# A change to a kernel

A Trainium2 kernel in raw Bass. Each change is traced through the code before it is run; then its result is given, and at the end why.

## The inputs

From the reference program:

~~~python
D_MODEL = 1024
BATCH = 1
SEQ = 1024
DEPTH = 2
GRID_W = 64
CTX_LEN = 256
F32 = jnp.float32
ALPHA = (2.0 * DEPTH) ** 0.25
BETA = (8.0 * DEPTH) ** -0.25
LN_EPS = 1e-5
NORM_EPS = 1e-6
NEG = -1e30
GLA_HEADS = 4
GLA_DK = 64
GLA_DV = 128
GLA_RANK = 16
GLA_TAU = 16.0
GLA_CHUNK = 64
NA_HEADS = 8
NA_DH = 64
NA_KH = 8
NA_KW = 16
ML_HEADS = 4
ML_DQK = 64
ML_DV = 128
ML_CHUNK = 64
SW_HEADS = 8
SW_KV_HEADS = 2
SW_DH = 64
SW_WINDOW = 128
SW_BLOCK = 128
ROPE_BASE = 10000.0
GLA_W = GLA_HEADS * GLA_DV
NA_W = NA_HEADS * NA_DH
ML_W = ML_HEADS * ML_DV
SW_W = SW_HEADS * SW_DH
EVEN_SPLITS = (GLA_HEADS * GLA_DK, GLA_HEADS * GLA_DK, GLA_W, GLA_W, 2 * GLA_RANK, NA_W, NA_W, NA_W, NA_W)
ODD_SPLITS = (ML_HEADS * ML_DQK, ML_HEADS * ML_DQK, ML_W, ML_W, 4 * ML_HEADS, SW_W, SW_KV_HEADS * SW_DH, SW_KV_HEADS * SW_DH, SW_W)
EVEN_IN = sum(EVEN_SPLITS)
ODD_IN = sum(ODD_SPLITS)
EVEN_OUT = GLA_W + NA_W
ODD_OUT = ML_W + SW_W
N_EVEN = (DEPTH + 1) // 2
N_ODD = DEPTH // 2
def setup_inputs(seed: int = 0) -> dict:
    key = jax.random.key(seed)
    ks = jax.random.split(key, 20)
    def nrm(k, shape, scale):
        return jax.random.normal(k, shape, F32) * scale
    ml_base = jnp.stack([jnp.full((ML_HEADS,), -1.0, F32), jnp.linspace(3.0, 6.0, ML_HEADS, dtype=F32)])
    return {
        'x': nrm(ks[0], (BATCH, SEQ, D_MODEL), 1.0),
        'c': nrm(ks[1], (BATCH, D_MODEL), 1.0),
        'ctx': nrm(ks[2], (BATCH, CTX_LEN, D_MODEL), 1.0),
        'c_ctx': nrm(ks[3], (D_MODEL,), 1.0),
        'w_ada': nrm(ks[4], (DEPTH, D_MODEL, 3 * D_MODEL), 0.5 * D_MODEL ** -0.5),
        'b_ada': nrm(ks[5], (DEPTH, 3 * D_MODEL), 0.02),
        'ln_g': 1.0 + nrm(ks[6], (DEPTH, D_MODEL), 0.02),
        'ln_b': nrm(ks[7], (DEPTH, D_MODEL), 0.02),
        'w_in_even': nrm(ks[8], (N_EVEN, D_MODEL, EVEN_IN), D_MODEL ** -0.5),
        'w_out_even': nrm(ks[9], (N_EVEN, EVEN_OUT, D_MODEL), BETA * EVEN_OUT ** -0.5),
        'gla_gate_w': nrm(ks[10], (N_EVEN, 2, GLA_RANK, GLA_HEADS * GLA_DK), GLA_RANK ** -0.5),
        'gla_gate_b': 2.0 + nrm(ks[11], (N_EVEN, 2, GLA_HEADS * GLA_DK), 0.1),
        'gla_norm_g': 1.0 + nrm(ks[12], (N_EVEN, GLA_W), 0.02),
        'na_rpb': nrm(ks[13], (N_EVEN, NA_HEADS, 2 * NA_KH - 1, 2 * NA_KW - 1), 0.1),
        'w_in_odd': nrm(ks[14], (N_ODD, D_MODEL, ODD_IN), D_MODEL ** -0.5),
        'w_out_odd': nrm(ks[15], (N_ODD, ODD_OUT, D_MODEL), BETA * ODD_OUT ** -0.5),
        'ml_gate_b': ml_base[None, None] + nrm(ks[16], (N_ODD, 2, 2, ML_HEADS), 0.1),
        'ml_norm_g': 1.0 + nrm(ks[17], (N_ODD, ML_W), 0.02),
        'sw_sink': nrm(ks[18], (N_ODD, SW_HEADS), 0.5),
    }
def setup_inputs(seed=0):
    import zlib
    import numpy as np
    out = dict(_drawn_inputs(seed))
    spreads = {}
    factors = {'ctx': 3.936,
     'c_ctx': 3.433,
     'b_ada': 6.716,
     'gla_gate_w': 4.282,
     'gla_gate_b': 8.0,
     'gla_norm_g': 38.57,
     'na_rpb': 64.0,
     'ml_norm_g': 60.042,
     'sw_sink': 64.0}
    for name, (base, spread) in spreads.items():
        noise = np.random.default_rng([zlib.crc32(name.encode()), seed]).standard_normal(out[name].shape)
        drawn = base * np.exp(spread * noise) if base else spread * noise
        out[name] = jnp.asarray(drawn.astype(out[name].dtype))
    for name, factor in factors.items():
        out[name] = (out[name] * factor).astype(out[name].dtype)
    return out
~~~

## The kernel

This version passes the check below. Parts that the changes do not touch are left out, as marked.

~~~python
from collections import namedtuple
from contextlib import ExitStack
import numpy as np
import concourse.bass as bass
from concourse import mybir
ALU = mybir.AluOpType
ACT = mybir.ActivationFunctionType
AX_X = mybir.AxisListType.X
F32 = mybir.dt.float32
P = 128
D = 1024
KT = D // P
LAT = 1024
CTX = 256
T = CTX + LAT
NT = T // P
CT = CTX // P
DEPTH = 2
# ... lines 19 to 25 left out
DH = 64
# ... lines 27 to 29 left out
BOX_R, BOX_C = 8, 16
# ... lines 31 to 44 left out
VG = 8 * 3 + CT
GATE_ROWS = 64
WBUFS = 5
CHUNKS_ALL = [(0, CTX), (CTX, 512), (CTX + 512, 512)]
# ... lines 49 to 103 left out
N_UNITS = (len(units_even(0)), len(units_odd(0)))
def early_gate(l, f):
    return l == 1 and f >= 4
def unit_of(uid):
    return (units_even if uid[1] == 0 else units_odd)(uid[2])[uid[3]]
# ... lines 109 to 206 left out
def turn_groups(unit):
    items = [(h, o, w) for h in range(2) for o, w, _ in unit.chunks]
    return [items[x:x + 4] for x in range(0, len(items), 4)]
# ... lines 210 to 219 left out
        turns = [("ptrans", *named(x), g) for g in range(len(turn_groups(named(x)[1])))] if 0 <= x < n else []
# ... lines 221 to 232 left out
    out, at = [], 0
    for j in range(4):
        last = j == 3
        to = len(steps) if last else (j + 1) * per - l
        weave = interleave if l else alternate
        out += weave([s for step in steps[at:to] for s in step], fills[j])
        at = to
# ... lines 240 to 325 left out
        for m, at in places.items():
# ... lines 327 to 329 left out
        after = gs[n + 1] if n + 1 < len(gs) else following
# ... lines 331 to 340 left out
def between(products, extra):
    ends = [i + 1 for i, s in enumerate(products)
            if s[0] != "mm" and (i + 1 == len(products) or products[i + 1][0] == "mm")
            or s[0] == "mm" and s[7] == 3 and (i + 1 == len(products) or products[i + 1][0] == "mm")]
    out, at, used = [], 0, 0
    for n, e in enumerate(ends):
        out += products[at:e]
        at = e
# ... lines 349 to 355 left out
def cut_after(steps, n):
    at = [i for i, x in enumerate(steps) if x[0] == "pair"][n]
# ... lines 358 to 368 left out
def moved(steps):
    out = [s for s in steps if s[0] != "gap"]
    names = [name_of(s) for s in out]
    for name, by in MOVED:
        at = names.index(name)
        names.insert(at + by, names.pop(at))
        out.insert(at + by, out.pop(at))
    return out
def make_schedule():
    s, depth = [("setup",)], 0
# ... lines 379 to 383 left out
    s += [("early_copy",)] + project(("lr",), "lr", CHUNKS_ALL)
# ... lines 385 to 388 left out
    gates = [project(("gate", 0, f), "gate", [c]) for f in range(8) for c in CHUNKS_ALL]
    fills = [between(qkv("na", j + 1), ada(1, range(8 * j, 8 * j + 8))) + [("vgather", j + 1)] for j in range(3)]
    fills.append(sum(gates[9:18], []))
    s += attention(0, fills, [sum(gates[3 * j:3 * j + 3], []) for j in range(3)])
    s += gates[18] + weight_sums(0, 0) + gates[19] + weight_sums(0, 1) + gates[21] + gates[22] + token_sums(0, 0)
    s += gates[20] + gates[23] + [("banks", 6)]
    s += with_sums(fast_projection(0, 0), [(0, weight_sums(0, 2)), (1, weight_sums(0, 3)), (2, token_sums(0, 1))])
    s += [("blend",)] + pace(paced(0, 0, 4.0, 2.6, 3.5, 1.3, 1.0), fast_projection(0, 1))
    gates = [[(kind, t0, n, Slot(), stage) for kind in ("gates", "gates_sum")]
             for (t0, n), stage in ((c, Slot()) for c in CHUNKS_ALL)]
    q, k, v = project(("ml", 0, "q"), "q", CHUNKS_LAT), project(("ml", 0, "k"), "k", CHUNKS_ALL), values("ml", 0)
    ready = [gates[0][0]] + k[:4] + [gates[0][1]] + v[:8]
    ready += [gates[1][0]] + q[:4] + [gates[1][1]] + k[4:8] + v[8:16]
    rest = [gates[2][0], q[4], gates[2][1]] + q[5:] + [("rows", 1)] + k[8:] + v[16:] + [("rows_exp",)]
# ... lines 403 to 416 left out
    at = third.index(next(x for x in third if x[0] == "pair" and x[2] == 6))
# ... lines 418 to 430 left out
    for (j, i), x in places + [((3, 6), token_sums(1, 0)[:2]), ((3, 7), token_sums(1, 0)[2:])]:
        at = last.index(("top", ("att", 1, j, i), unit_of(("att", 1, j, i)), 1)) + 1
# ... lines 433 to 441 left out
    for n, st in enumerate(s):
        if st[0] == "pair":
            last_use[st[4]] = n
    for n, st in enumerate(s):
# ... lines 446 to 460 left out
        at = {"mm": 5, "ada": 3, "ada_turn": 3, "lin_turn": 2, "rows_turn": 2, "gate0": 2, "gate_sums": 2, "gates": 3, "gates_sum": 3, "fast": 5, "pair": 4}.get(st[0])
        if at is not None and st[at] is not None:
            fresh, slot = st[at] not in banks, st[at]
            st[at] = banks.setdefault(st[at], len(banks))
            if fresh:
# ... lines 466 to 470 left out
                if st[0] == "pair":
                    in_use[b] = last_use[slot]
            elif st[0] == "pair":
                BANK_TURN[BANK_OF[st[at]]] = n
        if st[0] in ("mm", "rope"):
            staged = st[2] == "gate" or (st[2] in ("rq", "kk") and st[3] >= CTX)
            st[6] = stages.setdefault(st[6], len(stages)) if staged else None
        if st[0] in ("gates", "gates_sum"):
            st[4] = stages.setdefault(st[4], len(stages))
        if st[0] == "pair" and st[5] is not None:
# ... lines 481 to 487 left out
LAST_PRODUCT = {s[1]: s for s in SCHEDULE if s[0] == "mm" and s[2] != "lr"}
FIRST = [("ada", 0, _f) for _s in SCHEDULE if _s[0] == "ada" and _s[3] is None for _f in _s[2]]
PLAN = [("gla", 0, "q"), ("gla", 0, "k")]
for _s in SCHEDULE:
    for _k in ([("ada", _s[1], _f) for _f in _s[2]] if _s[0] == "ada" else [_s[1]] if _s[0] == "mm" else
               list(TILE_PAIRS[_s[1]]) if _s[0] == "tile_sum" and _s[2] == 0 else
               [("out", _s[1], 2 * _s[3] + (_s[4] == 4), _s[2])] if _s[0] == "fast" and _s[4] in (1, 4) else []):
# ... lines 495 to 497 left out
LAST_CHUNK = {s[1]: s[3] for s in SCHEDULE if s[0] == "mm"}
RESID = []
for _s in SCHEDULE:
    if _s[0] == "fast" and _s[4] == 1:
        RESID += [(_s[1], 2 * _s[3] + x, FAST[_s[1]][_s[2]][0], 2 * FAST[_s[1]][_s[2]][1]) for x in range(2)]
    elif _s[0] == "mm" and _s[2] == "out" and _s[7] == 0:
        RESID.append((_s[1][1], _s[1][2], _s[3], _s[4]))
RESID_AT = {x[:3]: i for i, x in enumerate(RESID)}
STAGED = {s[6]: s for s in SCHEDULE if s[0] == "mm" and s[7] == 0 and s[6] is not None}
LAST_STAGES = [sorted([s[6] for s in SCHEDULE[:[x[:2] for x in SCHEDULE].index(("fast", l))]
                       if s[0] == "mm" and s[7] == 0 and s[6] is not None]
                      + [s[5] for s in SCHEDULE[:[x[:2] for x in SCHEDULE].index(("fast", l))]
                         if s[0] == "pair" and s[3] == 0 and s[5] is not None])[-2:] for l in range(DEPTH)]
# ... lines 511 to 515 left out
def readers(pair):
    if pair[0] in ("gla", "ml"):
        return [("lin_pe", pair[0] == "ml", pair[1]), ("lin_dve", pair[0] == "ml", pair[1])]
    return [("att_pe", int(pair[0] == "sw"), pair[1])]
# ... lines 520 to 523 left out
def before(uid, n=1):
    _, l, j, i = uid
    i += j * N_UNITS[l] - n
    return None if i < 0 else ("att", l, i // N_UNITS[l], i % N_UNITS[l])
def number(uid):
    return uid[2] * N_UNITS[uid[1]] + uid[3]
def turn_banks():
    out, newest = {}, {}
    for s in SCHEDULE:
        if s[0] == "ptrans":
# ... lines 534 to 537 left out
def turned_by(uid, hh):
    return max(g for g, group in enumerate(turn_groups(unit_of(uid))) for item in group if item[0] == hh)
class Counts:
    def __init__(self, known, sems):
        self.known, self.sems, self.now, self.new = known, sems, {}, {}
    def up(self, name, *keys, by=1):
        self.now[name] = self.now.get(name, 0) + by
        for key in keys:
            assert key not in self.new, key
            self.new[key] = (name, self.now[name])
        return self.sems[name], by
    def at(self, key):
        name, value = self.known[key] if self.known is not None else ("vector_done", 1)
        return self.sems[name], value
    def last(self, name):
        return self.sems[name], self.now[name]
class Queue:
    def __init__(self, engine):
        self.engine, self.met = engine, {}
    def wait_ge(self, sem, value):
# ... lines 558 to 564 stand in the diff
           "first_spilled2", "first_spilled3", "stored1", "stored2", "stored3"] + [f"x_loaded{k}" for k in range(KT)] + [f"weight_loaded{i}" for i in range(WBUFS)])
def build(nc, a, known):
    with ExitStack() as stack:
        def sb(name, shape):
            return stack.enter_context(nc.sbuf_tensor(name, shape, F32))
        def bank(name, n=1):
            return stack.enter_context(nc.psum_tensor(name, [P, n * 512], F32))
        sems = {n: stack.enter_context(nc.semaphore(n)) for n in SEMS}
        c = Counts(known, sems)
        at, up = c.at, c.up
# ... lines 575 to 577 left out
        pair = sb("pair", [P, 2, 2 * T + VG * P])
# ... lines 579 to 591 left out
        stat = sb("stat", [P, 4, 8])
# ... lines 593 to 599 left out
        AV = TP[1][:, 0:P]
# ... lines 601 to 609 left out
        def pq(slot):
            return pair[:, slot, 0:T]
        def pk(slot):
            return pair[:, slot, T:2 * T]
        def pv(slot):
            return pair[:, slot, 2 * T:2 * T + NT * 2 * VW].rearrange("p (t h w) -> p t h w", t=NT, h=2)
        def pg(slot):
            return pair[:, slot, 2 * T:].rearrange("p (c n) -> p c n", n=P)
        def value_tiles(kind, t0):
            w, t = WEIGHT_AT[kind], t0 // P
            step = 1 if w % WBUFS < (w + 1) % WBUFS else -1
            return pv(pair_slot(kind)[0])[:, t:t + 2, ::step, 0:P]
# ... lines 622 to 625 left out
        def prob(uid, hh):
            buffers = (work[:, 0:1280], work[:, 1280:2560], pk(0) if uid[1] else kvT[:, :])
            return buffers[number(uid) % 3][:, hh * 640:(hh + 1) * 640]
        prob_t = [work[:, 2560 + x * 1408:2560 + (x + 1) * 1408] for x in range(2)]
# ... lines 630 to 661 left out
        def wait_bank(pe, u):
# ... lines 663 to 665 left out
            if isinstance(former, tuple):
                pe.wait_ge(*at(("softmax_dve", ("att", former[1], 3, N_UNITS[former[1]] - 1))))
            else:
                pe.wait_ge(*at(("proj_free", former)))
        def lin(at, n=2):
# ... lines 671 to 708 left out
        def by_heads(q, name):
            w = P if q["l"] else CHUNK
            o = w * q["d"][0]
            return const(name)[:, o:o + 2 * w].unsqueeze(1).broadcast_to([P, 2, 2 * w])
# ... lines 713 to 730 left out
        def raw_tile(l, f):
# ... lines 732 to 735 left out
            return pair[:, slot, o:o + D]
# ... lines 737 to 739 left out
        def token_part(m, k):
# ... lines 741 to 743 left out
            if m == 4 and k == 2:
                ap, k = pair[:, 1, 2 * T + VG * P - HALF:], 0
# ... lines 746 to 754 left out
        def rotated_queries(j):
            return pair[:, 0, 2 * T - CTX:3 * T - CTX] if j == 1 else pq(j % 2)
# ... lines 757 to 759 left out
        def token_sum(l, ps, m):
# ... lines 761 to 766 left out
            elif ps == 0:
                ap = (pair[:, 0, 4 * D:5 * D], pair[:, 1, 4 * D:5 * D], kvT[:, 0:D])[x]
# ... lines 769 to 785 left out
        first_at = ([yT[:, :, :].rearrange("p k t -> p (k t)")[:, x * D:(x + 1) * D] for x in range(8)]
                    + [work[:, x * D:(x + 1) * D] for x in range(4)]
                    + [pair[:, 1, x * D:(x + 1) * D] for x in range(4)])
# ... lines 789 to 804 left out
        def step_before(q, first=0, by=1):
            n = q["p"] * (NT - first) + q["i"] - first - by
# ... lines 807 to 811 left out
        def _(engine):
            sp = Queue(engine)
            for name, dst, src in (("cols", cols[:, :], a["cols"]), ("ident", consts[:, 0:P], a["consts"][:, 0:P])):
                nc.sync.dma_start(dst, src).then_inc(*up(f"{name}_loaded", ("loaded", name), by=16))
            sent = [0, 0]
            def load_weights(upto):
                while sent[0] < min(upto, len(PLAN)):
                    n = sent[0]
                    if n >= WBUFS:
                        sp.wait_ge(*at(("weight_used", n - WBUFS)))
                    nc.sync.dma_start(weights[:, n % WBUFS, :, :], a["weights"][n]).then_inc(
                        *up(f"weight_loaded{n % WBUFS}", ("weight", n), by=16))
                    sent[0] += 1
            def load_residuals(upto, layer):
                while sent[1] < min(upto, len(RESID)) and RESID[sent[1]][0] == layer:
                    (l, f, t0, n), i = RESID[sent[1]], sent[1]
                    if i >= 4:
                        sp.wait_ge(*at(("resid_used", i - 4)))
                    if f == 0 and t0 == (CTX if l else 0):
                        sp.wait_ge(*at(("att_pe", l, 3)))
                        sp.wait_ge(*at(("y_turned", l, 7)))
                        if l:
                            for ci in range(len(NORMS[0])):
                                sp.wait_ge(*at(("first_spill", ci)))
                                sp.wait_ge(*at(("spill", ci)))
                    src = a["x1T"] if l else a["xT"]
                    nc.sync.dma_start(x_stage[i % 4][:, 0:n], src[f, :, t0:t0 + n]).then_inc(
                        *up(f"residual_loaded{i % 4}", ("resid", i), by=16))
                    sent[1] += 1
            def load_raw(l, tiles_of):
                for f in tiles_of:
                    second = f == 4 if l and f // 2 == 2 else f % 2
                    nc.sync.dma_start(raw_tile(l, f).rearrange("p (k n) -> p k n", k=KT),
                                 a["weights"][WEIGHT_AT[("out", l, f, 0)]]).then_inc(
                        *up(f"raw_loaded{f // 2}", *([("raw", l, f // 2)] if second else []), by=16))
            def load_step(q):
                p, i = q["p"], q["i"]
                former, b = step_before(q, 0, 3), (p * NT + i) % 3
                if former and former[2] == NT - 1:
                    sp.wait_ge(*at(("scale_done", *former)))
                for d in range(2) if former and former[2] < NT - 1 else ():
                    sp.wait_ge(*at(("state", *former, 1, d)))
                if former and former[2] >= CT:
                    sp.wait_ge(*at(("attend_done", *former)))
                for x, (d, t) in enumerate(zip(q["d"], q["t"])):
                    rows, xs = slice(32 * d + 2 * p, 32 * d + 2 * p + 2), slice(t * P, (t + 1) * P)
                    if q["wanted"]:
                        nc.sync.dma_start(weigh(q).rearrange("p (h x n) -> p h x n", h=2, x=2)[:, :, x, :],
                                     a["rows"][rows, 0, xs].unsqueeze(0).broadcast_to([P, 2, P])).then_inc(
                            *up(f"exponents_loaded{b}", *([("exponents", p, i)] if x else []), by=16))
                    for h in range(2):
# ... lines 863 to 883 stand in the diff
                    sp.wait_ge(*at(("v_stored", j, t0)))
                for r in readers(prev) if prev else []:
                    sp.wait_ge(*at(r))
                for x in range(24):
                    src = value_chunk(j, x)
                    nr, nc_ = src.shape[0], src.shape[1]
                    nc.sync.dma_start(pg(slot)[0:nr * nc_, x, :], src).then_inc(*up(f"values_loaded{j % 2}", by=16))
                nc.sync.dma_start(pg(slot)[:, 24:26, :], a["values"][j, 0:CTX, :].rearrange("(t p) n -> p t n", p=P)).then_inc(
                    *up(f"values_loaded{j % 2}", ("filled", "na", j, "v"), by=16))
            def load_bias(j, hh):
                if j >= 1:
                    sp.wait_ge(*at(("softmax_dve", ("att", 0, j - 1, 7))))
                nc.sync.dma_start(tables[:, hh * BIAS:(hh + 1) * BIAS], a["bias"][2 * j + hh]).then_inc(
                    *up(f"bias_loaded{hh}", ("bias", j, hh), by=16))
            def load_x(k):
                if k < KT:
                    nc.sync.dma_start(hT[:, k, :], a["xT"][k]).then_inc(*up(f"x_loaded{k}", ("x", k), by=16))
            for g in range(4):
                for n in range(4 * g, 4 * g + 4):
                    nc.sync.dma_start(first_weights(n), a["weights"][len(PLAN) + n]).then_inc(
                        *up(f"first_loaded{g}", *([("first", g)] if n % 4 == 3 else []), by=16))
# ... lines 905 to 908 left out
            nc.sync.dma_start(vstage[:, 0, 0:256], a["lr_w"]).then_inc(*up("lr_loaded", ("lr_loaded",), by=16))
            for name, dst, src in (("gate_w", gate_w[:, :], a["gate_w"]),
                                   ("consts", consts[:, P:CONST_W], a["consts"][:, P:CONST_W])):
                nc.sync.dma_start(dst, src).then_inc(*up("constants_loaded", ("loaded", name), by=16))
            load_weights(WBUFS)
            for s in SCHEDULE:
                if s[0] == "ada" and s[3] is not None:
                    load_weights(WEIGHT_AT[("ada", s[1], s[2][0])] + WBUFS)
                if s[0] == "mm" and s[7] == 0:
                    if s[2] == "out":
                        load_residuals(RESID_AT[(s[1][1], s[1][2], s[3])] + 3, s[1][1])
                if s[0] == "mm" and LAST_PRODUCT.get(s[1]) == s:
                    load_weights(WEIGHT_AT[s[1]] + WBUFS + (s[1][2:] == ("v0",)))
                if s[0] == "fast" and s[4] == 1:
                    load_residuals(RESID_AT[(s[1], 2 * s[3] + 1, FAST[s[1]][s[2]][0])] + 3, s[1])
                if s[0] == "pair" and s[2] == 3 and s[3]:
                    load_weights(WEIGHT_AT[TILE_PAIRS[s[1]][1]] + WBUFS)
                if s[0] == "fast" and s[4] in (2, 4):
                    load_weights(WEIGHT_AT[("out", s[1], 2 * s[3] + (s[4] == 4), s[2])] + WBUFS)
                if s[0] == "scores" and s[1] == ("att", 0, 3, 4):
                    sp.wait_ge(*at(("att_pe", 0, 2)))
                    load_raw(0, range(4))
                if s[0] == "mm" and s[1] == ("gate", 0, 6) and s[7] == 0 and s[3] == 0:
                    sp.wait_ge(*at(("att_pe", 0, 3)))
                    load_raw(0, range(4, 8))
                if s[0] == "scores" and s[1] == ("att", 1, 1, 0):
                    sp.wait_ge(*at(("lin_pe", True, 1)))
                    sp.wait_ge(*at(("lin_dve", True, 1)))
                    load_raw(1, (0, 1, 2, 3, 5, 6))
                if s[0] == "scores" and s[1] == ("att", 1, 2, 2):
                    sp.wait_ge(*at(("att_pe", 1, 1)))
                    load_raw(1, (4,))
                if s[0] == "scores" and s[1] == ("att", 1, 3, 4):
                    sp.wait_ge(*at(("att_pe", 1, 2)))
                    load_raw(1, range(7, 8))
                if s[0] == "rows_store":
                    sp.wait_ge(*at(("rows_dve",)))
                    sp.wait_ge(*at(("rows_act",)))
                    nc.sync.dma_start(a["rows"][:, :, :], rows2).then_inc(*up("rows_stored", ("rows_stored",), by=16))
                    sp.wait_ge(*at(("rows_stored",)))
                if s[0] == "ml_load":
# ... lines 950 to 959 stand in the diff
                    load_bias(s[1][2] + 1, s[1][3] - 8)
                if s[0] == "next" and s[2] % 2:
                    ci, f = s[1:]
                    t0, n = NORMS[0][ci]
                    sp.wait_ge(*at(("x_after", 0, ci, f)))
                    nc.sync.dma_start(a["x1T"][f - 1:f + 1, :, t0:t0 + n].rearrange("k p n -> p k n"),
                                 yT[:, f - 1:f + 1, t0:t0 + n]).then_inc(
                        *up(f"first_spilled{ci}" if f == 1 else f"spilled{ci}",
                            *([("first_spill", ci)] if f == 1 else [("spill", ci)] if f == KT - 1 else []), by=16))
                if s[0] == "scale" and s[1] and s[3] % 2:
                    _, ci, f = s[1:]
                    t0, n = NORMS[1][ci]
                    for g in (f - 1, f):
                        sp.wait_ge(*at(("x_after", 1, ci, g)))
                    nc.sync.dma_start(a["out"][f - 1:f + 1, :, t0 - CTX:t0 - CTX + n].rearrange("k p n -> p k n"),
                                 yT[:, f - 1:f + 1, t0:t0 + n]).then_inc(
                        *up(f"stored{ci}", *([("stored", ci)] if f == KT - 1 else []), by=16))
                if s[0] == "centre" and s[1:] == (0, 0, 0):
                    sp.wait_ge(*at(("softmax_dve", ("att", 0, 3, 7))))
                    nc.sync.dma_start(tables[:, 0:TABLES_W], a["tables"]).then_inc(*up("tables_loaded", ("tables",), by=16))
            for ci in range(len(NORMS[0])):
                sp.wait_ge(*at(("first_spill", ci)))
                sp.wait_ge(*at(("spill", ci)))
            for ci in range(1, 4):
                sp.wait_ge(*at(("stored", ci)))
        @block.tensor
        def _(engine):
            pe = Queue(engine)
            def done(ins, *keys):
                ins.then_inc(*up("tensor_done", *keys))
# ... lines 990 to 992 left out
            def s_setup():
# ... lines 994 to 1034 left out
            def s_fast(l, ps, g, m, u):
# ... lines 1036 to 1060 left out
                done(last, ("fast", l, ps, g, m),
# ... lines 1062 to 1067 left out
            def s_mm(kind, dest, t0, n, u, stage, part):
                w = WEIGHT_AT.get(kind)
                src = yT if dest == "out" else hT
                if part == 0:
                    pe.wait_ge(*at(("lr_loaded",) if dest == "lr" else ("weight", w)))
# ... lines 1073 to 1123 left out
            def s_pair(g, m, part, u, stage):
# ... lines 1125 to 1155 left out
                if part:
                    used = {4: 1, 3: 0}.get(m)
                    done(last, ("pair", g, m), *([("weight_used", WEIGHT_AT[TILE_PAIRS[g][used]])] if used is not None else []))
            def s_gates(t0, n, u, stage):
# ... lines 1160 to 1168 left out
            def s_gates_sum(t0, n, u, stage):
# ... lines 1170 to 1173 left out
            def s_scores(uid, unit):
# ... lines 1175 to 1185 left out
                if before(uid):
                    pe.wait_ge(*at(("softmax_dve", before(uid))))
# ... lines 1188 to 1205 left out
            def s_ptrans(uid, unit, g):
# ... lines 1207 to 1209 left out
                if g == 1 and before(uid, 2):
                    pe.wait_ge(*at(("att_out", before(uid, 2))))
# ... lines 1212 to 1218 left out
            def s_pv(uid, unit):
                _, l, j, i = uid
                vals = kvV[:, :, :] if l else pg(att_slot(l, j))
                if l == 0 and i == 0:
                    pe.wait_ge(*at(("filled", "na", j, "v")))
                if before(uid):
                    pe.wait_ge(*at(("att_out", before(uid))))
                for g in range(len(turn_groups(unit))):
                    pe.wait_ge(*at(("pt", uid, g)))
                if number(uid) + 1 < 4 * N_UNITS[l] and len(turn_groups(unit_of(before(uid, -1)))) > 1:
                    pe.wait_ge(*at(("pt", before(uid, -1), 1)))
                nch = len(unit.chunks)
                for x, (o, w, place) in enumerate(unit.chunks):
                    for hh in range(2):
                        rows, at_col = slice(hh * DH, (hh + 1) * DH), (hh * nch + x) * P
                        last = nc.tensor.matmul(AV[rows, :], vals[0:w, place, rows],
                                                prob_t[i % 2][0:w, at_col:at_col + P], start=(x == 0),
                                                stop=(x == nch - 1))
                done(last, ("pv", uid), *([("att_pe", l, j)] if i == N_UNITS[l] - 1 else []))
# ... lines 1238 to 1313 left out
                        last = nc.tensor.matmul(out_of(1, h, x), buf(q, "at")[:, o:o + P], pv(lin_slot(1, p))[:, t, h, 0:VW],
                                                start=False, stop=True, skip_group_check=True)
# ... lines 1316 to 1350 left out
                            last = nc.tensor.matmul(out_of(l, h, x)[r, :], buf(q, "at")[r, o:o + CHUNK],
                                                    pv(lin_slot(l, p))[r, t, h, 0:P], start=False,
                                                    stop=False, skip_group_check=True)
# ... lines 1354 to 1419 left out
        def _(engine):
            dve = Queue(engine)
            V = nc.vector
            def link(ins, *keys):
                ins.then_inc(*up("vector_done", *keys))
                dve.wait_ge(*c.last("vector_done"))
            def s_setup():
# ... lines 1427 to 1442 left out
            def s_ada_turn(l, fs, u):
# ... lines 1444 to 1451 left out
                if fs[0] >= 16:
                    gates = mods[:, l, fs[0]:fs[0] + 4, :]
# ... lines 1454 to 1460 left out
            def s_mm(kind, dest, t0, n, u, stage, part):
# ... lines 1462 to 1522 left out
            def s_fast(l, ps, g, m, u):
# ... lines 1524 to 1540 left out
                if m != 1 and m != 5:
                    dve.wait_ge(*at(("fast", l, ps, g, m)))
# ... lines 1543 to 1590 left out
            def s_pair(g, m, part, u, stage):
# ... lines 1592 to 1596 left out
                dve.wait_ge(*at(("pair", g, m)))
# ... lines 1598 to 1656 left out
            def s_top(uid, unit, hh):
# ... lines 1658 to 1661 left out
                if before(uid, 3):
                    dve.wait_ge(*at(("turned", before(uid, 3), turned_by(before(uid, 3), hh))))
# ... lines 1664 to 1671 left out
            def s_recip(uid, unit):
# ... lines 1673 to 1676 left out
                if before(uid, 4):
                    dve.wait_ge(*at(("sums_kept", before(uid, 4))))
                link(V.reciprocal(st[:, 6:8], st[:, 2:4]), ("recip", uid))
            def s_ptrans(uid, unit, g):
                _, l, j, i = uid
                if g % 2:
                    dve.wait_ge(*at(("turned", uid, g)))
                    if before(uid, 2):
                        dve.wait_ge(*at(("pv", before(uid, 2))))
                    n = len(turn_groups(unit)[g]) * P
                    link(V.tensor_copy(prob_t[i % 2][:, 512 * g:512 * g + n], TP[1][:, 0:n]), ("pt", uid, g))
            def s_pv(uid, unit):
                _, l, j, i = uid
                dve.wait_ge(*at(("pv", uid)))
                dve.wait_ge(*at(("sums_gated" if l else "sums_loaded", uid)))
                at_col = 2 * len(unit.chunks) * P
                sums, y = prob_t[i % 2][:, at_col:at_col + P], AV
                if unit.box is not None:
                    sums, y = (x.rearrange("p (r c) -> p r c", c=BOX_C) for x in (sums, y))
                link(V.tensor_tensor(unit_tokens(yT[:, 4 + j, :], unit), y, sums, ALU.mult), ("att_out", uid),
                     *([("y_turned", l, 4 + j)] if i == N_UNITS[l] - 1 else []))
# ... lines 1698 to 1710 left out
                link(V.tensor_scalar(last_sums[:, 2 * d + p, lo:lo + m], ends, 1.0 / GLA_TAU, None, ALU.mult), ("sums", x))
# ... lines 1712 to 1733 left out
                link(V.tensor_tensor(two(buf(q, "at")), attended(), two(weigh(q)), ALU.mult), ("attend_done", 1, p, i))
# ... lines 1735 to 1786 left out
                link(V.tensor_tensor(two(buf(q, "at")), of_two(2), by_heads(q, "mask"), ALU.mult), ("attend_done", l, p, i))
# ... lines 1788 to 1806 left out
            def s_lin_out(q):
# ... lines 1808 to 1817 left out
                sums = osum[i % 2].rearrange("p (h x n) -> p h x n", h=2, x=2)
# ... lines 1819 to 1848 left out
            def s_rows(part):
# ... lines 1850 to 1865 left out
                chunks, back = slice(lo // P, hi // P), slice(hi - 1, lo - 1 if lo else None, -1)
                link(V.memset(R[4][:, lo:hi], 1.0))
                link(V.memset(C[4][f, chunks, 0], 0.0))
                link(V.memset(C[4][b, chunks, P - 1], 0.0))
# ... lines 1870 to 1888 left out
                m = rowm[:, :].unsqueeze(2).broadcast_to([GATE_ROWS, n, P])
                link(V.tensor_tensor(rows2[:, 1, :].rearrange("p (c n) -> p c n", n=P), uc, m, ALU.add))
                for r, e in ((f, P - 1), (b, 0)):
                    ul = uc[r, :, e:e + 1].broadcast_to([32, n, P])
                    link(V.tensor_tensor(C[6][r, :, :], C[0][r, :, :], ul, ALU.add), *([("rows_dve",)] if e == 0 else []))
            def s_centre(l, ci, f):
# ... lines 1895 to 1898 left out
                if tail(l, ci):
                    if f % 2 == 0:
                        h = hT[:, f:f + 2, t0:t0 + n]
                        link(V.tensor_tensor(h, h, mean_neg[:, 0:n].unsqueeze(1).broadcast_to([P, 2, n]), ALU.add),
# ... lines 1903 to 1917 left out
            def s_scale(l, ci, f):
                t0, n = NORMS[l][ci]
                dve.wait_ge(*at(("rstd", l, ci)))
                if tail(l, ci):
                    if f % 2 == 0:
                        h = hT[:, f:f + 2, t0:t0 + n]
                        link(V.tensor_tensor(h, h, rstd[:, 0:n].unsqueeze(1).broadcast_to([P, 2, n]), ALU.mult),
# ... lines 1925 to 1935 left out
            def s_blend():
                scale, shift = mods[:, 1, 8:16, :], mods[:, 1, 0:8, :]
                g, b = (col(x, 0, KT).unsqueeze(2).broadcast_to([P, KT, 2]) for x in ("ln_g", "ln_b"))
# ... lines 1939 to 1946 left out
            part = {"setup": s_setup, "ada": s_ada, "ada_turn": s_ada_turn,
                    "modulate": s_modulate, "mm": s_mm, "fast": s_fast, "wsum": s_wsum, "tsum": s_tsum,
                    "pair": s_pair, "token_last": s_token_last, "quarter_gated": s_quarter_gated, "quarter_turned": s_quarter_turned,
                    "rope": s_rope, "top": s_top, "recip": s_recip, "ptrans": s_ptrans, "pv": s_pv,
# ... lines 1951 to 1958 left out
        def _(engine):
            act = Queue(engine)
            def link(ins, *keys):
                ins.then_inc(*up("scalar_done", *keys))
# ... lines 1963 to 1965 left out
            def s_setup():
# ... lines 1967 to 1969 left out
            def s_gates(t0, n, u, stage):
# ... lines 1971 to 1973 left out
            def s_gates_sum(t0, n, u, stage):
# ... lines 1975 to 1982 left out
            def s_early_copy():
# ... lines 1984 to 1993 left out
            def s_mm(kind, dest, t0, n, u, stage, part):
# ... lines 1995 to 2019 left out
                elif dest == "v":
# ... lines 2021 to 2025 left out
                    nc.scalar.dma_start(a["values"][kind[1], t0:t0 + n, :].rearrange("(t p) n -> p t n", p=P), tiles_of).then_inc(
                        *up(f"values_stored{ci}", ("v_stored", kind[1], t0), by=16))
# ... lines 2028 to 2044 left out
            def s_pair(g, m, part, u, stage):
# ... lines 2046 to 2048 left out
                if m == 1:
                    act.wait_ge(*at(("pair", g, 1)))
# ... lines 2051 to 2059 left out
                if kind[0] == "sw":
                    act.wait_ge(*at(("pair", g, 2)))
# ... lines 2062 to 2066 left out
                elif m == 2:
                    act.wait_ge(*at(("pair", g, 2)))
# ... lines 2069 to 2075 left out
            def s_fast(l, ps, g, m, u):
# ... lines 2077 to 2079 left out
                act.wait_ge(*at(("fast", l, ps, g, m)))
# ... lines 2081 to 2086 left out
                run(partial(0 if m == 1 else 1, n), PJ[BANK_OF[u]][:, 0:n], ACT.Copy,
                    [("first_kept" if m == 1 else "fifth_kept", l, ps, g)])
            def s_exp(uid, unit):
                _, l, j, i = uid
                st, (_, n) = stat[:, number(uid) % 4, :], unit_cols(unit)
                for hh in range(2):
                    act.wait_ge(*at(("softmax_max", uid, hh)))
                    if l:
                        run(st[:, 4 + hh:5 + hh], col("sink", j + 4 * hh), ACT.Exp, bias=st[:, hh:hh + 1])
                    pr = prob(uid, hh)[:, 0:n]
# ... lines 2097 to 2102 stand in the diff
                if before(uid, 2):
# ... lines 2104 to 2109 stand in the diff
                    act.wait_ge(*at(("g", x - 2)))
                n = CHUNKS_ALL[GATE_UNITS[x][0]][1]
                na = gate_temp[x % 2][:, 0:n]
                run(na, gate_bank(x, u), ACT.Abs)
                run(na, na, ACT.Exp, scale=-1.0)
                run(na, na, ACT.Ln, [("gate_log", x)], bias=col("one", 0))
            def s_lin_scale(q):
                l, p, i = q["l"], q["p"], q["i"]
                for d, t in zip(q["d"], q["t"]):
                    act.wait_ge(*at(("sums", gate_unit(t, d, p))))
# ... lines 2120 to 2197 left out
            def s_scale(l, ci, f):
                t0, n = NORMS[l][ci]
                act.wait_ge(*at(("scaled", l, ci, f)))
                if l == 0:
                    parts = [(1, 0, CTX), (0, CTX, n)] if t0 == 0 else [(0, t0, t0 + n)]
                    for w, lo, hi in parts:
                        run(hT[:, f, lo:hi], yT[:, f, lo:hi], ACT.Identity,
                            ([("h1_made", ci, f)] + ([("h1", ci)] if f == KT - 1 else [])) if w == 0 else [],
                            scale=blend[:, 0, f, w:w + 1], bias=blend[:, 1, f, w:w + 1])
                    return
                if tail(l, ci) and f >= TAIL_ACT:
                    return
# ... lines 2210 to 2216 stand in the diff
            for s in SCHEDULE:
                if s[0] in part:
                    part[s[0]](*s[1:])
        @block.gpsimd
        def _(engine):
            pool = Queue(engine)
            def s_ptrans(uid, unit, g):
                if uid[1] and g == len(turn_groups(unit)) - 1:
                    _, l, j, i = uid
                    t0 = max(x[0] for x in CHUNKS_LAT if x[0] <= unit.t * P)
                    pool.wait_ge(*at(("sums_loaded", uid)))
                    pool.wait_ge(*at(("gate_early", 4 + j, t0)))
                    at_col = 2 * len(unit.chunks) * P
                    sums = prob_t[i % 2][:, at_col:at_col + P]
                    nc.gpsimd.tensor_tensor(sums, sums, unit_tokens(yT[:, 4 + j, :], unit), ALU.mult).then_inc(
                        *up("pool_done", ("sums_gated", uid)))
            def linked(ins, *keys):
                ins.then_inc(*up("pool_done", *keys))
                pool.wait_ge(*c.last("pool_done"))
# ... lines 2236 to 2245 left out
            def s_tile_sum(g, x):
                one, two = tile_of(g, 0), tile_of(g, 1)
                a11, a12, a21, a22 = one[:, 0:4], one[:, 4:8], two[:, 0:4], two[:, 4:8]
                if x == 0:
                    pool.wait_ge(*at(("weight", WEIGHT_AT[TILE_PAIRS[g][1]])))
                    if g:
                        pool.wait_ge(*at(("pair", g - 1, 5)))
# ... lines 2253 to 2258 left out
                elif x == 2:
                    if g:
                        pool.wait_ge(*at(("pair", g - 1, 6)))
                    linked(nc.gpsimd.tensor_tensor(sum_two, sum_one, a11, ALU.subtract), ("tile_sum", g, 2))
                else:
                    pool.wait_ge(*at(("pair", g, 2)))
# ... lines 2265 to 2273 left out
            part = {"ptrans": s_ptrans, "tile_sum": s_tile_sum, "token_parts": s_token_parts,
# ... lines 2275 to 2279 left out
def constants():
# ... lines 2281 to 2283 left out
    parts = {
        "ident": np.eye(P), "ones": np.ones((P, P)),
        "reset": np.broadcast_to(np.arange(512) % CHUNK > 0, (P, 512)) * 1.0,
# ... lines 2287 to 2295 left out
def layer1_tables(w_odd):
# ... lines 2297 to 2302 left out
    nf = DH // 4
    freqs = (np.float32(10000.0) ** (-np.arange(nf, dtype=np.float32) / np.float32(nf))).astype(np.float32)
    pos = np.arange(LAT)
    for r in range(P):
        where = (pos // GRID_W if r % DH < DH // 2 else pos % GRID_W).astype(np.float32)
# ... lines 2308 to 2311 left out
def weight_tiles(w):
    we, wo_e, wod, wo_o, wa = w["w_in_even"][0], w["w_out_even"][0], w["w_in_odd"][0], w["w_out_odd"][0], w["w_ada"]
    order = np.concatenate([np.r_[j * DH:(j + 1) * DH, (4 + j) * DH:(5 + j) * DH] for j in range(4)])
# ... lines 2315 to 2317 left out
        for to, fr in starts:
# ... lines 2319 to 2362 left out
def layouts(w):
# ... lines 2364 to 2371 left out
    put("sink", np.broadcast_to(w["sw_sink"].reshape(1, 8), (P, 8)))
# ... lines 2373 to 2390 left out
def declare(nc, arrays):
# ... lines 2392 to 2394 left out
    a["sums"] = nc.dram_tensor("sums", (DEPTH, 4 * max(N_UNITS), 2, P), F32, kind="Internal").ap()
    a["rows"] = nc.dram_tensor("rows", (GATE_ROWS, 2, T), F32, kind="Internal").ap()
# ... lines 2397 to 2409 left out
~~~

## The check

Each version is built for the chip and then run in the instruction-level simulator with its race detector on. The run must end, and the outputs must be finite and agree with the reference within bounds. A version can fail by a data race, a semaphore race, a deadlock, NaN or inf, wrong values, a read of memory that it has not written, or a refusal by the build. The simulator fills memory that was never written with NaN and refuses most reads of bytes that still belong to an earlier tile. The race detector takes semaphore waits and drains, with what follows from them, as order. Queue order serves between TensorE's matmuls and transposes, except in the row-tile case below; on another engine it does not order a compute instruction's write after an earlier compute instruction's read, whatever the distance. It also counts as data races, when nothing orders them, two engines on one PSUM bank and 32-partition quadrant, reads included; two matmuls from different row tiles of one tiling mode into one bank and quadrant; and two Pool instructions in which different Q7 cores both read or both write the same 16 partitions, the cores being counted from each operand's start partition. A wait on an engine's compute instruction covers its earlier compute instructions. Most reads of SBUF or PSUM bytes last written under another tensor's name are refused, padding included.

## Change 1, to the kernel above

~~~diff
--- before.py
+++ after.py
@@ -558,7 +558,7 @@
         if self.met.get(id(sem), 0) < value:
             self.met[id(sem)] = value
             self.engine.wait_ge(sem, value)
-SEMS = (["sums_kept", "sums_loaded0", "sums_loaded1", "values_stored0", "values_stored1", "values_stored2", "values_loaded0", "values_loaded1", "first_loaded0", "first_loaded1", "first_loaded2", "first_loaded3", "pool_done", "tensor_done", "vector_done", "scalar_done", "constants_loaded", "cols_loaded", "ident_loaded", "lr_loaded", "tables_loaded",
+SEMS = (["sums_kept0", "sums_kept1", "sums_loaded0", "sums_loaded1", "values_stored0", "values_stored1", "values_stored2", "values_loaded0", "values_loaded1", "first_loaded0", "first_loaded1", "first_loaded2", "first_loaded3", "pool_done", "tensor_done", "vector_done", "scalar_done", "constants_loaded", "cols_loaded", "ident_loaded", "lr_loaded", "tables_loaded",
          "residual_loaded0", "residual_loaded1", "residual_loaded2", "residual_loaded3", "bias_loaded0", "bias_loaded1", "rows_stored", "exponents_loaded0", "exponents_loaded1",
          "exponents_loaded2", "decays_loaded0", "decays_loaded1", "decays_loaded2"]
         + ["raw_loaded0", "raw_loaded1", "raw_loaded2", "raw_loaded3"] + ["spilled0", "spilled1", "spilled2", "spilled3", "first_spilled0", "first_spilled1",
@@ -863,21 +863,6 @@
                         nc.sync.dma_start(decays(q)[h * DH:(h + 1) * DH, x * P:(x + 1) * P],
                                      a["rows"][rows, 1, xs][h:h + 1, :].broadcast_to([DH, P])).then_inc(
                             *up(f"decays_loaded{b}", *([("decays", p, i)] if x and h else []), by=16))
-            def keep_sums(uid):
-                sp.wait_ge(*at(("recip", uid)))
-                for h in range(2):
-                    nc.sync.dma_start(a["sums"][uid[1], number(uid), h, :].unsqueeze(1),
-                                      stat[:, number(uid) % 4, 6 + h:7 + h]).then_inc(
-                        *up("sums_kept", *([("sums_kept", uid)] if h else []), by=16))
-            def spread_sums(uid, unit):
-                at_col = 2 * len(unit.chunks) * P
-                sp.wait_ge(*at(("sums_kept", uid)))
-                if before(uid, 2):
-                    sp.wait_ge(*at(("att_out", before(uid, 2))))
-                for h in range(2):
-                    nc.sync.dma_start(prob_t[uid[3] % 2][h * DH:(h + 1) * DH, at_col:at_col + P],
-                                      a["sums"][uid[1], number(uid), h:h + 1, :].broadcast_to([DH, P])).then_inc(
-                        *up(f"sums_loaded{number(uid) % 2}", *([("sums_loaded", uid)] if h else []), by=16))
             def gather_values(j):
                 slot, prev = pair_slot(("na", j))
                 for t0, _ in CHUNKS_ALL:
@@ -950,10 +935,6 @@
                     load_step(s[1])
                 if s[0] == "vgather":
                     gather_values(s[1])
-                if s[0] == "recip":
-                    keep_sums(s[1])
-                if s[0] == "ptrans" and s[3] == len(turn_groups(s[2])) - 1:
-                    spread_sums(s[1], s[2])
                 if s[0] == "lin_scale" and s[1]["l"] == 0 and s[1]["p"] == 1 and s[1]["i"] < 2:
                     load_bias(0, s[1]["i"])
                 if s[0] == "scores" and s[1][1] == 0 and s[1][2] < 3 and s[1][3] in (8, 9):
@@ -2097,6 +2078,12 @@
                     run(pr, pr, ACT.Exp, [("softmax_act", uid, hh)], scale=-1.0, bias=st[:, hh:hh + 1],
                         accum_out=st[:, 2 + hh:3 + hh])
             def s_ptrans(uid, unit, g):
+                if g == 0:
+                    act.wait_ge(*at(("recip", uid)))
+                    for h in range(2):
+                        nc.scalar.dma_start(a["sums"][uid[1], number(uid), h, :].unsqueeze(1),
+                                            stat[:, number(uid) % 4, 6 + h:7 + h]).then_inc(
+                            *up(f"sums_kept{number(uid) % 2}", *([("sums_kept", uid)] if h else []), by=16))
                 if g % 2:
                     return
                 act.wait_ge(*at(("turned", uid, g)))
@@ -2104,6 +2091,20 @@
                     act.wait_ge(*at(("att_out", before(uid, 2))))
                 n = len(turn_groups(unit)[g]) * P
                 run(prob_t[uid[3] % 2][:, 512 * g:512 * g + n], TP[0][:, 0:n], ACT.Copy, [("pt", uid, g)])
+            def spread_sums(uid):
+                at_col = 2 * len(unit_of(uid).chunks) * P
+                act.wait_ge(*at(("sums_kept", uid)))
+                if before(uid, 2):
+                    act.wait_ge(*at(("att_out", before(uid, 2))))
+                for h in range(2):
+                    nc.scalar.dma_start(prob_t[uid[3] % 2][h * DH:(h + 1) * DH, at_col:at_col + P],
+                                        a["sums"][uid[1], number(uid), h:h + 1, :].broadcast_to([DH, P])).then_inc(
+                        *up(f"sums_loaded{number(uid) % 2}", *([("sums_loaded", uid)] if h else []), by=16))
+            def s_pv(uid, unit):
+                if number(uid) == 0:
+                    spread_sums(uid)
+                if number(uid) + 1 < 4 * N_UNITS[uid[1]]:
+                    spread_sums(before(uid, -1))
             def s_gate0(x, u):
                 act.wait_ge(*at(("gate", x)))
                 if x >= 2:
@@ -2210,7 +2211,7 @@
                 scale = {"scale": col("ln_g", l * 8 + f)} if tail(l, ci) else {}
                 run(yT[:, f, t0:t0 + n], hT[:, f, t0:t0 + n], ACT.Identity, [("x_after", l, ci, f)],
                     bias=col("ln_b", l * 8 + f), **scale)
-            part = {"setup": s_setup, "early_copy": s_early_copy, "mm": s_mm, "fast": s_fast, "pair": s_pair, "gates": s_gates, "gates_sum": s_gates_sum, "exp": s_exp, "ptrans": s_ptrans,
+            part = {"setup": s_setup, "early_copy": s_early_copy, "mm": s_mm, "fast": s_fast, "pair": s_pair, "gates": s_gates, "gates_sum": s_gates_sum, "exp": s_exp, "ptrans": s_ptrans, "pv": s_pv,
                     "gate0": s_gate0, "lin_scale": s_lin_scale, "ml_mask": s_ml_mask, "lin_square": s_lin_square, "lin_turn": s_lin_turn,
                     "rows": s_rows, "rows_exp": s_rows_exp, "rows_turn": s_rows_turn,
                     "centre": s_centre, "rstd": s_rstd, "scale": s_scale}
~~~

### Trace

1. Hunks, in order.
 - `SEMS`: `sums_kept` becomes `sums_kept0` and `sums_kept1`.
 - Sync engine: `keep_sums` and `spread_sums` are removed, and with them SP's waits on `recip`, `sums_kept` and `att_out`.
 - Sync loop: the two calls at `recip` and at the last `ptrans` group are removed.
 - Scalar `s_ptrans`: at `g == 0` it waits for `recip` and issues two DMAs from `stat[..., 6:8]` to `a["sums"]`.
 - Scalar: new `spread_sums(uid)` into `prob_t[i % 2][:, at_col:at_col + P]`, and new `s_pv`, which spreads unit 0 itself and then the next unit.
 - Scalar `part`: `"pv": s_pv` is added.

2. Semaphore names. Every remaining `up` and `at` goes through the key `("sums_kept", uid)`, so `c.known` gives the parity name. The old name is used in no other printed line. The list has 63 names after the change, below the 256 that the Trainium skill's overview gives per NeuronCore. `sums_loaded0/1` are now incremented by the Scalar block only, as are both `sums_kept` names. `up` therefore counts in one queue's program order.

3. `unit_of(uid).chunks` against the old `s[2].chunks`: the attention steps carry `unit_of(...)` objects, and the Vector side computes `at_col = 2 * len(unit.chunks) * P` for the same uid. With 5 chunks `at_col` is 1280 and the end 1408, the exact width of one `prob_t`. With 2 chunks it is 512 to 640. Reader and writer agree.

4. First trips. Number 0: `ptrans(0, g=0)` waits `recip(0)` and sends two DMAs, so `sums_kept0` becomes 32. Number 1 does the same on `sums_kept1`, becoming 32. At `pv(0)`, `spread_sums(0)` waits `sums_kept0 >= 32`, has no `before(uid, 2)`, and sends two DMAs on `sums_loaded0`, to 32. Then `spread_sums(1)` waits `sums_kept1 >= 32` and raises `sums_loaded1` to 32. At `pv(1)`, `spread_sums(2)` waits `sums_kept0 >= 64` and `att_out(0)`. At `pv(38)` of layer 0 (if it has 40 units), number 39 is spread; at `pv(39)` the guard `number(uid) + 1 < 4 * N_UNITS` stops it. No unit is missed or sent twice.

5. Does Scalar at `pv(u)` wait on a store it has not issued yet? `sums_kept(u+1)` is sent at `ptrans(u+1, 0)`. The schedule lines are left out, but PE's `s_pv` waits `("pt", before(uid, -1), 1)`. That copy needs PE's own `ptrans(u+1, 1)`, which must therefore precede `pv(u)` in the common schedule, across a change of j as well. For a next unit with only one group that line does not speak; uniform placing by `turns` makes it likely, and the deciding lines are left out.

6. Can `recip(u)` come after `ptrans(u, 0)` so that Scalar's wait stalls? The former SP code issued the store at `recip` and waited for it at the last `ptrans`, on one queue, so `recip` precedes the last group. Were it between groups, Vector would need only `turned(u, 1)` before reaching it, and PE's group 1 is not shown to need Scalar's copy of group 0. `recip` reads `st[:, 2:4]`, which Scalar's own `s_exp` wrote earlier. Its other wait, `sums_kept(u-4)`, is on a store sent four units back. No cycle is seen.

7. Semaphore race on `sums_kept`: the Trainium skill's DMA page warns that two DMAs in flight on one semaphore can fill each other's count. Here u and u+2 share one. `sums_kept(u)` is awaited by Scalar at `pv(u-1)`. `keep(u+2)` comes at `ptrans(u+2, 0)`, and PE's group 1 of that unit waits `att_out(u)`, so `pv(u)` is earlier than that group. Since `ptrans(u+2)` comes one unit later than `ptrans(u+1)`, `pv(u-1)` lies before it. Both DMAs of u have then fully landed. With one semaphore, `keep(1)` would be issued before `sums_kept(0)` is awaited; the parity split removes exactly that. The two DMAs of one u share a count, but the only key is the full 32.

8. Semaphore race on `sums_loaded`: `spread(u+2)` follows a wait on `att_out(u)`. Vector's `s_pv(u)` waits either `sums_loaded(u)` or, in layer 1, `sums_gated(u)`, which Pool raises after its own wait on `sums_loaded(u)`. So every reader of the earlier value is done before the next increments. For layer 1 number 0 there is no `att_out` wait, yet `sums_kept` → `recip` → Vector's self-waiting `link` covers the layer 0 `att_out` instructions.

9. Memory of the store. The DMA reads `stat[:, number % 4, 6:8]` after `recip`. Within a layer the next writer is `recip(u+4)`, behind `sums_kept(u)`. Each unit has its own DRAM row `a["sums"][l, number]`. The read back waits for the full count, which the DMA page names as the sole order between DMAs.

10. Memory of the spread. Earlier users of `prob_t[i % 2]` are unit u-2: PE reads by `pv`, Vector reads of the sums, Pool in layer 1. `att_out(u-2)` follows all three. Scalar's and Vector's copies of u-2, which may cover the columns if chunk counts differ, precede that `pv`. Copies of u itself end at `at_col`. Copies of u+2 on Scalar wait `att_out(u)`; on Vector they follow the linked `att_out`. For numbers 0 and 1, order over older use of `work` comes through `recip`, hence through softmax and scores. The SP queue's incidental earlier order over other users of `work` cannot be fully traced, since those lines are left out.

11. Is there a forward dependency now? In layer 1 Pool waits `sums_loaded(u)` at `ptrans(u, last)`, while Scalar now issues that at `pv(u-1)`, later in the schedule by step 5. Pool stands still over that stretch. A cycle needs another Pool step in that gap, such as a `tile_sum` or `token_parts`, plus something before `pv(u-1)` that waits on it and on which Scalar in turn waits. The placement of fills by `interleave` is left out. `spread(u)` itself waits `att_out(u-2)`, which needs Pool's `ptrans(u-2)`, already passed. Unit 0 of layer 1 is the longest such stretch, up to `pv(0)`. Open, but narrow.

12. Legality. DMAs from the Scalar queue exist already (`a["values"]` store). The shapes, the [128, 1] column and the broadcast source are those of the removed code. ACTIVATE neighbours write `prob_t` columns below `at_col` and `st[2:6]`, disjoint from these DMAs. SP loses waits on `recip` and `att_out`; its remaining DMAs name their own waits in the printed lines.

13. Weighing. No certain fault is found. The riskiest new access is the spread one unit ahead into `prob_t`; `act.wait_ge(*at(("att_out", before(uid, 2))))` closes it, and the parity semaphores close the count. The remaining risks are a Pool cycle around a layer 1 fill, first, and lost incidental order through SP, second. The forecast is that the version passes.

Verdict before the run: it passes the check (chance of passing: 79 in 100).

### Result

The version passed the check.

## Why change 1 passed

A near version failed with a semaphore race:

~~~text
SemaphoreRace: Activation (I-11653) waits for semaphore $100 sums_kept >= 32, which can be met by Activation (I-11615) (incremented it to 16), Activation (I-11616) (incremented it to 32) and also by Activation (I-11633) (incremented it to 48), Activation (I-11634) (incremented it to 64): on hardware the wait may pass after either.
~~~

From that version to this one:

~~~diff
--- before.py
+++ after.py
@@ -559,5 +559,5 @@
             self.met[id(sem)] = value
             self.engine.wait_ge(sem, value)
-SEMS = (["sums_kept", "sums_loaded0", "sums_loaded1", "values_stored0", "values_stored1", "values_stored2", "values_loaded0", "values_loaded1", "first_loaded0", "first_loaded1", "first_loaded2", "first_loaded3", "pool_done", "tensor_done", "vector_done", "scalar_done", "constants_loaded", "cols_loaded", "ident_loaded", "lr_loaded", "tables_loaded",
+SEMS = (["sums_kept0", "sums_kept1", "sums_loaded0", "sums_loaded1", "values_stored0", "values_stored1", "values_stored2", "values_loaded0", "values_loaded1", "first_loaded0", "first_loaded1", "first_loaded2", "first_loaded3", "pool_done", "tensor_done", "vector_done", "scalar_done", "constants_loaded", "cols_loaded", "ident_loaded", "lr_loaded", "tables_loaded",
          "residual_loaded0", "residual_loaded1", "residual_loaded2", "residual_loaded3", "bias_loaded0", "bias_loaded1", "rows_stored", "exponents_loaded0", "exponents_loaded1",
          "exponents_loaded2", "decays_loaded0", "decays_loaded1", "decays_loaded2"]
@@ -2084,5 +2084,5 @@
                         nc.scalar.dma_start(a["sums"][uid[1], number(uid), h, :].unsqueeze(1),
                                             stat[:, number(uid) % 4, 6 + h:7 + h]).then_inc(
-                            *up("sums_kept", *([("sums_kept", uid)] if h else []), by=16))
+                            *up(f"sums_kept{number(uid) % 2}", *([("sums_kept", uid)] if h else []), by=16))
                 if g % 2:
                     return
~~~

The place most likely to break is the store count. Scalar now issues the stores at `ptrans` group 0, but first waits on them in `s_pv`. At `pv` of number 0 it spreads number 0 and then number 1, so the stores of both units are already out before either wait.

In the near version both units raise one `sums_kept`. I-11615 and I-11616 take it to 16 and 32, I-11633 and I-11634 to 48 and 64, and the wait I-11653 asks for 32. These are likely the stores of numbers 0 and 1. The later pair can fill the count while the first has not landed. That is the message's rule, and the Trainium skill's DMA page gives the same warning for DMAs in flight that share a semaphore.

`up(f"sums_kept{number(uid) % 2}", ...)` gives the units separate counts, each awaited at the full 32. Reuse comes two units later: `sums_kept` of u is awaited at `pv` of u-1 (number 0 of a layer at its own `pv`), before the stores of u+2; part of that schedule order is left out. In the original, SP issued the stores at `recip` and waited at the same unit's last `ptrans`, likely before the next unit's stores.

The destination is kept by `act.wait_ge(*at(("att_out", before(uid, 2))))`.

The trace in hindsight. One step is false in a detail: step 7 puts the wait on `sums_kept(u)` at `pv(u-1)` for every u, but number 0 of a layer is awaited at its own `pv`, as step 4 says. Step 7 still decided the case: it saw that with one semaphore `keep(1)` is issued before `sums_kept(0)` is awaited, which is the near version's message. Recounted: 63 semaphore names, columns 1280 to 1408 for 5 chunks, 512 to 640 for 2, and 32 per unit from two DMAs.

Steps 5, 6 and 7 rest partly on left-out schedule lines; step 4's 40 units is stated only as a condition. The pass settles, for this schedule in the simulator, the open doubts of step 10 (lost incidental order through SP) and step 11 (a Pool cycle in layer 1). Neither appears in the passing version. It shows nothing about a chip.

To carry over. When DMA issue moves ahead of the wait on it, list which units' DMAs are in flight at that wait; those that share a semaphore can fill each other's count, so give each unit in flight its own.
